# A change to a kernel

A Trainium2 kernel in raw Bass. Each change is traced through the code before it is run; then its result is given, and at the end why.

## The inputs

From the reference program:

~~~python
D_MODEL = 1024
BATCH = 1
SEQ = 512
DEPTH = 2
HEAD_DIM = 64
MLA_HEADS = 8
MLA_NOPE = 64
MLA_ROPE = 32
MLA_V = 64
MLA_Q_LORA = 384
MLA_KV_LORA = 256
ROPE_THETA = 10000.0
SWA_HEADS = 8
SWA_KV_HEADS = 2
SWA_WINDOW = 128
REL_BUCKETS = 32
REL_MAX_DIST = 128
FOX_HEADS = 16
D_FF = 4 * D_MODEL
D_PLE = 256
BLOCK_Q = 128
DN_ALPHA = (2 * DEPTH) ** 0.25
DN_BETA = (8 * DEPTH) ** -0.25
NORM_EPS = 1e-5
NEG_INF = -1e30
N_EVEN = (DEPTH + 1) // 2
N_ODD = DEPTH // 2
EVEN_SPLIT = (MLA_Q_LORA, MLA_KV_LORA, MLA_ROPE, SWA_HEADS * HEAD_DIM,
              SWA_KV_HEADS * HEAD_DIM, SWA_KV_HEADS * HEAD_DIM)
EVEN_IN = MLA_Q_LORA + MLA_KV_LORA + MLA_ROPE + (SWA_HEADS + 2 * SWA_KV_HEADS) * HEAD_DIM
EVEN_MIX = MLA_HEADS * MLA_V + SWA_HEADS * HEAD_DIM
ODD_SPLIT = (FOX_HEADS * HEAD_DIM, FOX_HEADS * HEAD_DIM, FOX_HEADS * HEAD_DIM, FOX_HEADS)
ODD_IN = 3 * FOX_HEADS * HEAD_DIM + FOX_HEADS
ODD_MIX = FOX_HEADS * HEAD_DIM
DEPTH_2 = 1
CHUNK = 64
N_BRANCH = 4
def setup_inputs(seed=0):
    out = dict(first_inputs(seed))
    for name, value in second_inputs(seed + 1).items():
        if name != "x":
            out[name + "_2"] = value
    return out
def setup_inputs(seed=0):
    import zlib
    import numpy as np
    out = dict(_drawn_inputs(seed))
    spreads = {}
    factors = {'ev_q_norm': 8.0,
     'ev_kv_norm': 8.0,
     'ev_sinks': 59.196,
     'ple_b_gate': 5.858,
     'norm_mem_2': 4.621,
     'rel_bias': 3.662,
     'hgrn_norm_2': 4.006,
     'pool_scale_2': 2.9}
    for name, (base, spread) in spreads.items():
        noise = np.random.default_rng([zlib.crc32(name.encode()), seed]).standard_normal(out[name].shape)
        drawn = base * np.exp(spread * noise) if base else spread * noise
        out[name] = __import__('jax').numpy.asarray(drawn.astype(out[name].dtype))
    for name, factor in factors.items():
        out[name] = (out[name] * factor).astype(out[name].dtype)
    return out
~~~

## The kernel

This version passes the check below. Parts that the changes do not touch are left out, as marked.

~~~python
import itertools
import math
from contextlib import ExitStack
import numpy as np
import concourse.bass as bass
from concourse import mybir
F32, F32R, BF16, I32 = mybir.dt.float32, mybir.dt.float32r, mybir.dt.bfloat16, mybir.dt.int32
ALU, ACT, AX = mybir.AluOpType, mybir.ActivationFunctionType, mybir.AxisListType
P = 128
T = 512
D = 1024
DT = D // P
# ... lines 13 to 15 left out
NMEM = 256
# ... lines 17 to 61 left out
        assert (sem, key) not in self.found, (sem, key)
        self.found[sem, key] = self.now[sem]
    def value(self, sem, key):
        return self.known[sem, key] if self.known is not None else 1
# ... lines 66 to 71 left out
def program(nc, known, t):
    cnt = Counts(known)
    ctx = ExitStack()
    with ctx:
        sem = {n: ctx.enter_context(nc.semaphore(n)) for n in SEMS}
# ... lines 77 to 81 left out
        PB = [ctx.enter_context(nc.psum_tensor(f"PB{i}", [P, T], F32)) for i in range(8)]
# ... lines 83 to 96 left out
        XH = sb("XH", [P, DT, T], F32R)
        XL = sb("XL", [P, DT, T], F32R)
        acc_at = top[0]
        ACC = sb("ACC", [P, DT, T], F32)
# ... lines 101 to 123 left out
        CQH = region("CQH", [P, 3, T], F32R)
        CQL = region("CQL", [P, 3, T], F32R)
        CKH = region("CKH", [P, 2, T], F32R)
        CKL = region("CKL", [P, 2, T], F32R)
# ... lines 128 to 187 left out
        MV = region("MV", [P, 2, NMEM], F32)
# ... lines 189 to 195 left out
        IQ = region("IQ", [P, 4, T], F32)
# ... lines 197 to 234 left out
        PZ = at("PZ", [P, 2, 528], F32, acc_at)
        PA = at("PA", [P, 2, 528], F32, acc_at + 4224)
        PBf = at("PBf", [P, 2, 528], F32, acc_at + 8448)
        PO = at("PO", [P, 2, T], F32, zone2 + 18432)
        CNT = at("CNT", [P, 2, T], F32, zone2)
# ... lines 240 to 273 left out
        def wait(eng, name, key):
            eng.wait_ge(sem[name], cnt.value(name, key))
        def done(ins, name, key):
            ins.then_inc(sem[name], 1)
            cnt.note(name, key)
# ... lines 279 to 285 left out
        def evac_of(eng, m):
            eng.wait_ge(evac[m % 2], m // 2 + 1)
# ... lines 288 to 314 left out
        def lin_parts(pe, st, tiles, rh, rl, m=P, n=T, k0=0, mo=0, i=0, per=0, perm=0, before=None):
# ... lines 316 to 367 left out
        def pe_scores(pe, kind, g, qb):
            ns = [item(kind, 2 * g + e, qb) for e in range(2)]
            ks = keys(kind, qb)
            lo = (ks[0] - qb + 1) * P if kind == "swa" else 0
# ... lines 372 to 374 left out
            for e in range(2):
                if ns[e] >= 2:
                    wait(pe, score_read(ns[e] - 2), ns[e] - 2)
# ... lines 378 to 387 left out
            for e in range(2):
                q, k, _ = operands(kind, 2 * g + e)
# ... lines 390 to 409 left out
        def pe_values(pe, kind, g):
# ... lines 411 to 413 left out
            if kind == "fox":
                pe.wait_ge(sem["misc_free"], cnt.value("misc_free", ("vp", g)))
            if kind == "swa" and g == 0:
                pe.wait_ge(sem["misc_free"], cnt.value("misc_free", "vs"))
            if kind == "mla":
                pe.wait_ge(sem["misc_free"], cnt.value("misc_free", ("v4", g)))
# ... lines 420 to 423 left out
            for c, (j, q0, q1) in enumerate(parts):
                first = c == 0
                if kind == "swa":
                    first = q0 not in seen
# ... lines 428 to 431 left out
                for e in range(2):
                    x = pe.matmul(PB[6][e * 64:e * 64 + 64, q0 * P:q1 * P], vs[e](j), PT[:, e, j, q0 * P:q1 * P], start=first, stop=lastp)
            done(x, "pv", gp)
        def nothing(c):
            pass
        def steps_of(kinds, n_pairs):
            return [(kind, g, qb) for kind in kinds for g in range(n_pairs) for qb in range(TT)]
        def pe_attend(pe, kinds, n_pairs, between=nothing, start=None):
            steps = steps_of(kinds, n_pairs)
            pe_scores(pe, *steps[0])
            if start:
                start()
            for c, (kind, g, qb) in enumerate(steps):
                if c + 1 < len(steps):
                    pe_scores(pe, *steps[c + 1])
                if qb == 0 and c:
                    pe_values(pe, *steps[c - 1][:2])
                pe_transposes(pe, kind, g, qb)
                between(c)
            pe_values(pe, *steps[-1][:2])
        def dve_max(dve, kind, g, qb):
            for e in range(2):
# ... lines 454 to 458 left out
                if kind in ("swa", "fox"):
                    lo = (ks[0] - qb + 1) * P if kind == "swa" else 0
                    if n >= 2:
                        wait(dve, exp_read(n - 2), n - 2)
# ... lines 463 to 467 left out
                    bias = BIAS[:, h, lo:lo + w] if kind == "swa" else BC[:, g % 2, e, 0:w]
                    least = SINK[:, h:h + 1] if kind == "swa" else 3e38
                    done(dve.tensor_tensor_reduce(SW[:, e, lo:lo + w], PB[2 + e][:, lo:lo + w], bias, 1.0, least,
# ... lines 471 to 476 left out
        def act_exp(act, kind, g, qb, e):
# ... lines 478 to 484 left out
            if kind in ("swa", "fox"):
                lo = (ks[0] - qb + 1) * P if kind == "swa" else 0
                hi = 257 if kind == "swa" else w
                act.wait_ge(sem["biased"], cnt.value("biased", n))
                done(act.activation(PR[:, e, 0:hi - lo], SW[:, e, lo:hi], ACT.Exp, bias=st[:, 1:2], scale=-1.0,
# ... lines 490 to 494 left out
        def dve_normalise(dve, kind, g, qb):
            for e in range(2):
# ... lines 497 to 499 left out
                wait(dve, exp_read(n), n)
# ... lines 501 to 512 left out
        def out_parts(kind):
            if kind in ("dsa", "mem"):
                br = 2 if kind == "dsa" else 3
                return YHI[br], YLO[br]
            return {"swa": (OSH, OSL), "mla": (OMH, OML), "fox": (XH, XL)}[kind]
# ... lines 518 to 521 left out
            done(act.activation(out_parts(kind)[0][:, tile], PB[6][:], ACT.Copy), "o_hi", gp)
        def dve_out(dve, kind, pair):
            gp = pair_of(kind, pair)
            tile = pair
# ... lines 526 to 535 stand in the diff
                for e in range(2):
                    act_copy_transposed(act, kind, g, qb, e)
                    if c + 1 < len(steps):
                        act_exp(act, *steps[c + 1], e)
                between(c)
            act_out(act, *steps[-1][:2])
        def dve_attend(dve, kinds, n_pairs, between=nothing):
            steps = steps_of(kinds, n_pairs)
            dve_max(dve, *steps[0])
            for c, (kind, g, qb) in enumerate(steps):
                dve_normalise(dve, kind, g, qb)
                if c + 1 < len(steps):
                    dve_max(dve, *steps[c + 1])
                if qb == 0 and c:
                    dve_out(dve, *steps[c - 1][:2])
                between(c)
            dve_out(dve, *steps[-1][:2])
        def pe_misc(pe, k, fn):
            if misc_order[k] > 0:
                pe.wait_ge(sem["misc_free"], cnt.value("misc_free", misc_keys[misc_order[k] - 1]))
            done(fn(), "misc", k)
        def small_bank_free(eng, k):
            if misc_order[k] > 0:
                eng.wait_ge(sem["misc_free"], cnt.value("misc_free", misc_keys[misc_order[k] - 1]))
        def ln_pe(pe, key):
            def mean():
                pe.wait_ge(sem["sum7"], cnt.value("sum7", (key, DT - 2)))
                pe.matmul(PB[7][:], ONES[:], SUM1, start=True, stop=False)
                evac_of(pe, M_LN[key] + DT - 1)
# ... lines 565 to 570 left out
        def rsqrt_act(act, key, width, eps, n=T, bufs=None):
            r = (bufs or (RS, TMP, VT))[0]
            act.wait_ge(sem["misc"], cnt.value("misc", ("var", key)))
# ... lines 574 to 576 left out
        def rsqrt_dve(dve, key, width, eps, n=T, bufs=None):
            r, v, q = bufs or (RS, TMP, VT)
            dve.wait_ge(sem["rs_ln"], cnt.value("rs_ln", key))
            done(dve.tensor_scalar(v[:, 0:n], PB[7][:, 0:n], 1.0 / width, eps, ALU.mult, ALU.add), "misc_free", ("var", key))
            dve.wait_ge(sem["rs_exp"], cnt.value("rs_exp", key))
            done(dve.tensor_tensor(q[:, 0:n], r[:, 0:n], r[:, 0:n], ALU.mult), "chain_d", ("n1", key))
            dve.wait_ge(sem["misc_free"], cnt.value("misc_free", ("var", key)))
# ... lines 584 to 589 left out
        def square_of(act, key, j):
            evac_of(act, M_LN[key] + j)
# ... lines 592 to 611 left out
        def ln_act(act, key, b):
            act.wait_ge(sem["misc"], cnt.value("misc", ("mean", key)))
# ... lines 614 to 622 left out
            for j in range(DT):
                act.wait_ge(sem["norm"], cnt.value("norm", (key, j)))
                done(act.activation(XH[:, j], ACC[:, j], ACT.Identity, bias=VEC[:, b + j:b + j + 1]), "x_hi", (key, j))
        def ln_pool(pool, key, b):
            sum2 = SUM2[key[:3]]
            for j in range(1, DT - 1):
                evac_of(pool, M_LN[key] + j)
# ... lines 630 to 642 left out
        def ln_dve(dve, key, g, b):
# ... lines 644 to 654 left out
            done(dve.scalar_tensor_tensor(PB[6][:], PB[7][:], 1.5, RS[:], ALU.add, ALU.mult), "misc_free", ("mean", key))
            dve.wait_ge(sem["misc_free"], cnt.value("misc_free", ("mean", key)))
# ... lines 657 to 689 left out
        misc_keys += [
# ... lines 691 to 693 left out
                     ("var", "mixpre"), "mv", ("pw", 0), ("pw", 1), "iwt", "svt",
# ... lines 695 to 711 left out
        M_MQ = 0
        M_IN = 2
        M_OUT = M_IN + 12 + 16 + 16 + 48 + 2 + 8
        M_OUT += 1 + 24 + 8 + 48 + 2 + 8
        M_MQ = M_OUT + 4
        M_GATE = {3: M_MQ + 12, 1: M_MQ + 28, 2: M_MQ + 56, 0: M_MQ + 72}
# ... lines 718 to 742 left out
        def _(sp):
# ... lines 744 to 762 left out
            def second_loads():
# ... lines 764 to 768 left out
                first = [2760, 2888, 1536, 1664, 2176, 2304, 2432, 2560, 2688, 2048, 1792, 1920]
                last = [512 + c * P for c in range(4)] + [c * P for c in range(4)] + [1024, 1152, 1280, 1408]
                def gate_loads(br):
# ... lines 772 to 788 left out
                        branch_load(3)
                        return
                    for i in range(4):
# ... lines 792 to 804 stand in the diff
                for c in last:
                    loadn(W[:, :, c:c + P], 8, P)
                sp.wait_ge(sem["topk"], cnt.value("topk", "mask"))
# ... lines 808 to 823 left out
            sp.wait_ge(sem["zeroed"], cnt.value("zeroed", "relb"))
# ... lines 825 to 849 left out
            sp.wait_ge(sem["misc_free"], cnt.value("misc_free", "bandv"))
            sp.dma_start(band_dram, BV).then_inc(sem["band_out"], 16)
            sp.dma_start(CST[:, 0:C_OH - C_ANTI], t["tab_a"][:, C_ANTI:C_OH]).then_inc(sem["small_in"], 16)
            sp.wait_ge(sem["zeroed"], cnt.value("zeroed", "vrow"))
# ... lines 854 to 916 left out
        def _(pool):
# ... lines 918 to 923 left out
            pool.wait_ge(sem["zeroed"], cnt.value("zeroed", "kr"))
# ... lines 925 to 933 left out
            def x_squares(j):
                pool.wait_ge(sem["sq2"], cnt.value("sq2", ("mixpre", j)))
# ... lines 936 to 938 left out
            def mem_sums(k):
                pool.wait_ge(sem["sq2"], cnt.value("sq2", ("mem", k)))
# ... lines 941 to 950 left out
            pool.wait_ge(sem["rn"], cnt.value("rn", ("mixpre", DT - 1)))
            done(pool.memset(PZ[:, :, 0:16], 0.0), "zeroed", "pz")
            done(pool.memset(TMP[:], 1.0), "zeroed", "tmp")
            pool.wait_ge(sem["zeroed"], cnt.value("zeroed", "tmp"))
# ... lines 955 to 990 left out
        def _(pe):
# ... lines 992 to 1009 left out
            for k in range(TT):
                pe.wait_ge(sem[f"x_in{k}"], 16)
                for j in range(DT):
                    if k == 0 and j == DT - 1:
                        pe.wait_ge(sem["misc_free"], cnt.value("misc_free", "bandv"))
# ... lines 1015 to 1022 left out
            def x_before(key):
                return lambda k: wait(pe, "x_lo", (key, k))
# ... lines 1025 to 1039 left out
            def mem_squares():
# ... lines 1041 to 1046 left out
                done(go(), "varb", "mem")
            def lin_pair(rh, rl, before):
                pair = [lin_parts(pe, st, [8], rh, rl, before=before), lin_parts(pe, st, [8], rh, rl, k0=1, mo=1)]
                for _ in itertools.zip_longest(*pair):
                    pass
                st.n += 2
                st.m += 2
            def second_pe():
                def mem_ready(k):
                    if k % 2:
                        pe.wait_ge(sem["misc_free"], cnt.value("misc_free", ("memt", k // 2)))
                    else:
                        pe.wait_ge(sem["r_lo"], cnt.value("r_lo", ("mem", k)))
# ... lines 1060 to 1063 left out
                def x_squares():
                    pe.wait_ge(sem["xsum"], cnt.value("xsum", DT - 2))
                    pe.matmul(PB[7][:], ONES[:], SUM1, start=True, stop=False)
                    pe.wait_ge(sem["sq2"], cnt.value("sq2", ("mixpre", DT - 1)))
                    return pe.matmul(PB[7][:], ONES[:], SQR[:, 1], start=False, stop=True)
                mem_kv(0)
                mem_kv(1)
                pe_misc(pe, ("var", "mixpre"), x_squares)
                mem_kv(2)
# ... lines 1073 to 1089 stand in the diff
                    if c in (2, 3):
                        pool_out(c - 2)
                    if c in (4, 5):
                        evac_of(pe, st.m - 1)
                        turn(("iwt", "svt")[c - 4], VT, 4)
                    if c < 7:
                        lin1(8, XH, XL)
                evac_of(pe, M_MQ + 1)
                evac_of(pe, M_MQ)
                pe.wait_ge(sem["misc_free"], cnt.value("misc_free", "mv"))
                pe_attend(pe, ("mem",), 2, mem_between, lambda: lin1(8, XH, XL))
# ... lines 1101 to 1120 left out
                def gate_parts(br, o):
# ... lines 1122 to 1124 left out
                    for k in range(DT):
                        pe.matmul(PB[m % 2][:], WH[:, n % 4, k], XH[:, k], start=k == 0, stop=False)
                        pe.matmul(PB[m % 2][:], WH[:, n % 4, k], XL[:, k], start=False, stop=False)
                        x = pe.matmul(PB[m % 2][:], WL[:, n % 4, k], XH[:, k], start=False, stop=k == DT - 1)
# ... lines 1129 to 1131 left out
                def gated(br):
                    for o in range(DT):
                        yield from gate_parts(br, o)
                        if o == 0:
                            if br == 1:
                                pe.wait_ge(sem["misc_free"], cnt.value("misc_free", ("pw", 1)))
                            else:
                                pe.wait_ge(sem["o_lo"], cnt.value("o_lo", pair_of("mem" if br == 3 else "dsa", 1)))
                        branch_out(br, o)
                        yield
                evac_of(pe, M_MQ + 8)
                evac_of(pe, M_MQ + 7)
# ... lines 1144 to 1146 left out
                for r in range(24):
# ... lines 1148 to 1151 left out
                    x = pe.matmul(PB[2 + r % 2][:, 0:(qb + 1) * P], IQ[rr, ih // 2, qb * P:qb * P + P], IK2[rr, 0:(qb + 1) * P], start=True, stop=True)
                    done(x, "ix", r)
                    next(fill)
                for _ in fill:
# ... lines 1156 to 1159 left out
                def hgrn_tiles():
                    for c in range(12):
                        yield from lin_parts(pe, st, [8], XH, XL)
                        st.n += 1
                        st.m += 1
                        if c in (9, 10):
                            evac_of(pe, st.m - 2)
# ... lines 1167 to 1179 stand in the diff
                q = 0
                fill = itertools.chain(gated(2), *(gate_parts(0, o) for o in range(6)))
                def level_fill(n):
                    for _ in range(n):
                        next(fill)
# ... lines 1185 to 1188 left out
                for lv in range(8):
                    wait(pe, "hg_x", (lv, 1)) if lv < 7 else wait(pe, "hg_small", "qk")
# ... lines 1191 to 1218 left out
                pe.wait_ge(sem["misc_free"], cnt.value("misc_free", ("hv", 1)))
# ... lines 1220 to 1232 left out
                for _ in fill:
                    pass
                def last_gate(o):
                    for _ in gate_parts(0, o):
# ... lines 1237 to 1251 left out
                lin_loop([8], 8, MGH, MGL, first=lambda k: wait(pe, "r_lo", ("merged", k)))
# ... lines 1253 to 1272 left out
                def y_turn(j):
                    pe.wait_ge(sem["z"], cnt.value("z", j))
                    wait(pe, *(("ot_in", j - 4) if j >= 4 else ("xt_in", j + 4)))
# ... lines 1276 to 1278 left out
                for c, n in enumerate(HID):
                    hb = sum(HID[:c])
                    if c == 0:
                        lin_pair(XH, XL, lambda k: wait(pe, "r_lo", ("ffnpre", k)))
                        for e in range(2):
                            lin1(8, XH, XL)
# ... lines 1285 to 1294 left out
                    if c == 0:
                        lin_loop([8, n - 8], 8, H2, L2, first=lambda k: pe.wait_ge(sem["hsp"], HP + hb + k + 1))
# ... lines 1297 to 1318 left out
            pe.wait_ge(sem["zeroed"], cnt.value("zeroed", "ones"))
# ... lines 1320 to 1352 left out
            def fill(events):
                for what, i in events:
# ... lines 1355 to 1378 left out
                    elif what == "kswap":
                        pe.wait_ge(sem["zeroed"], cnt.value("zeroed", "kr"))
# ... lines 1381 to 1426 left out
            def mlp(l):
                for half in range(2):
# ... lines 1429 to 1434 left out
                    lin_loop([8, 8], 8, HH, HL, first=lambda k: pe.wait_ge(sem["h_lo"], hb + k + 1))
# ... lines 1436 to 1508 left out
        def _(act):
# ... lines 1510 to 1514 left out
            act.wait_ge(sem["zeroed"], cnt.value("zeroed", "eps"))
# ... lines 1516 to 1530 left out
            def skip():
                hi_ahead(act, st)
                nxt()
# ... lines 1534 to 1539 left out
            def event(what, i):
# ... lines 1541 to 1556 left out
                elif what == "ukv":
                    step()
                    b, ub = st.bank(0)
                    if i == 0:
                        act.wait_ge(sem["misc"], cnt.value("misc", "vs"))
                    elif i % 2 == 0:
                        act.wait_ge(sem["misc"], cnt.value("misc", ("v4", i // 2 - 1)))
                    out_of_bank((K96[0:64, i], slice(0, 64), 1.0), (VT[i % 2 * 64:i % 2 * 64 + 64, :], slice(64, 128), 1.0))
                elif what == "var":
                    if i == "cq":
                        act.wait_ge(sem["zeroed"], cnt.value("zeroed", "eps"))
# ... lines 1568 to 1583 left out
            act_attend(act, ("swa", "mla"), 4, mixer_between)
            def split_loop(tiles, outs):
                with act.Fori(0, tiles // 4) as i:
                    for k in range(4):
                        hi_ahead(act, st, k, i, 4)
                st.n += tiles
# ... lines 1590 to 1611 left out
            def ple(l):
                def after(o):
# ... lines 1614 to 1616 left out
                    else:
                        if o >= 2:
                            act.wait_ge(sem["xsum"], cnt.value("xsum", max(o - 2, 1)))
                        done(act.activation(SQR[:, o % 2], X[:, o], ACT.Square), "sq2", ("mixpre", o))
                for what in PLE_TILES:
                    hi_ahead(act, st)
                    if isinstance(what, int):
# ... lines 1624 to 1633 left out
                        for k in MEM_TURNED.get(what, ()) if l == 1 else ():
                            act.wait_ge(sem["misc"], cnt.value("misc", ("memt", k)))
                            for j in range(2 * k, 2 * k + 2):
                                g = V2["norm_mem_2"] + j
                                done(act.activation(MH[:, j], PB[7][:, j % 2 * NMEM:(j % 2 + 1) * NMEM], ACT.Copy, scale=VEC2[:, g:g + 1]), "r_hi", ("mem", j))
                            done(act.activation(SQM[:, 2 * k:2 * k + 2], PB[7][:].rearrange("p (j n) -> p j n", n=NMEM), ACT.Square), "sq2", ("mem", k))
                    st.n += 1
                after(DT - 1)
            def copy_out(dst, parts=None, scale=1.0):
                step()
                b, ub = st.bank(0)
                for d, rows in (parts or [(dst, slice(0, P))]):
                    x = act.activation(d, PB[b][rows, 0:d.shape[-1]], ACT.Copy, scale=scale)
                x.then_inc(evac[b], 1)
                nxt()
# ... lines 1649 to 1655 left out
            def second_act():
                act.wait_ge(sem["zeroed"], cnt.value("zeroed", "eps6"))
                act.wait_ge(sem["varb"], cnt.value("varb", "mem"))
                done(act.activation(MRB[0][:], PB[6][:, 0:NMEM], ACT.Ln, bias=EPS6[:], scale=1.0 / D), "rs_ln", "mem")
                act.wait_ge(sem["rs_ln"], cnt.value("rs_ln", "mem"))
                done(act.activation(MRB[0][:], MRB[0][:], ACT.Exp, scale=-0.5), "rs_exp", "mem")
# ... lines 1662 to 1665 left out
                rsqrt_act(act, "mixpre", D, EPS6)
                for j in range(DT):
                    act.wait_ge(sem["rn"], cnt.value("rn", ("mixpre", j)))
                    done(act.activation(XH[:, j], ACC[:, j], ACT.Copy), "r_hi", ("mixpre", j))
                    if j in (0, 1):
                        hi_ahead(act, st)
                        nxt()
                for c in range(2):
# ... lines 1674 to 1680 stand in the diff
                    if c in (2, 3):
                        j = c - 2
                        act.wait_ge(sem["misc"], cnt.value("misc", ("pw", j)))
                        g = V2["pool_scale_2"] + j
                        done(act.activation(YHI[1][:, j], PB[7][:], ACT.Copy, scale=VEC2[:, g:g + 1]), "y_hi", ("pool", j))
                    if c == 3:
                        copy_out(None, [(VT[:], slice(0, P)), (IK2[0:64], slice(0, 64)), (IK2[64:128], slice(0, 64))])
                    if c == 4:
                        act.wait_ge(sem["misc"], cnt.value("misc", "iwt"))
                        copy_out(None, [(VT[:], slice(0, P)), (SK2[0:64], slice(0, 64)), (SK2[64:128], slice(0, 64))])
# ... lines 1691 to 1697 stand in the diff
                        hi_ahead(act, st)
                    lin_ready(act, st)
                    if at_ >= 2:
                        act.wait_ge(sem["merge"], cnt.value("merge", at_ - 2))
                    m = gate_bank(br, o)
                    act.activation(GTT[o % 2][:], PB[m % 2][:], ACT.Tanh, scale=0.5).then_inc(evac[m % 2], 1)
                    if o % 2 == 0:
                        st.n += 1
                    hi_ahead(act, st)
                    st.n += 1
                for r in range(24):
                    w = (r // 8 + 2) * P
# ... lines 1710 to 1717 stand in the diff
                    gate_act(1, o)
                st.m += 32
                def hgrn_logs(c):
# ... lines 1721 to 1723 left out
                        done(act.activation(FC[:], FC[:], ACT.Ln), "hg_e", "ln2")
                    if c == 14:
                        act.wait_ge(sem["hg_small"], cnt.value("hg_small", "scan"))
# ... lines 1727 to 1733 stand in the diff
                        elif k < 10:
                            act.wait_ge(sem["misc"], cnt.value("misc", ("hv", 0) if k == 9 else "svt"))
                            copy_out(VT[:])
                        else:
                            copy_out(HG[:, k - 10])
                        if k == 3:
                            evac_of(act, st.m - 1)
                            evac_of(act, st.m - 2)
# ... lines 1742 to 1748 left out
                        done(act.activation(KK[:], KK[:], ACT.Exp, scale=-1.0), "hg_e", "inv")
                    if c == 5:
                        hgrn_logs(9)
# ... lines 1752 to 1758 stand in the diff
                level_exp(0)
                gate_act(2, 0)
                for lv in range(7):
                    level_exp(lv + 1)
                    gate_act(2, lv + 1)
# ... lines 1764 to 1843 left out
                for j in range(DT):
                    act.wait_ge(sem["rn"], cnt.value("rn", ("ffnpre", j)))
                    done(act.activation(XH[:, j], PB[4 + j % 2][:], ACT.Copy), "r_hi", ("ffnpre", j))
# ... lines 1847 to 1898 left out
                act.wait_ge(sem["misc"], cnt.value("misc", "rms_tok"))
# ... lines 1900 to 1914 left out
            def project(j, part):
# ... lines 1916 to 1922 left out
                else:
                    if j:
                        act.wait_ge(sem["misc"], cnt.value("misc", ("vp", j - 1)))
# ... lines 1926 to 1943 left out
        def _(dve):
# ... lines 1945 to 1948 left out
            dve.wait_ge(sem["misc"], cnt.value("misc", "bandv"))
            done(dve.tensor_copy(BV, PB[7][0:8, 0:384]), "misc_free", "bandv")
# ... lines 1951 to 1970 left out
            def skip():
                lo_ahead(dve, st)
                nxt()
            def vectors():
                dve.wait_ge(sem["misc"], cnt.value("misc", "vec"))
                done(dve.tensor_copy(VEC[:], PB[7][:, 0:P]), "misc_free", "vec")
                dve.wait_ge(sem["misc"], cnt.value("misc", "vec2"))
                done(dve.tensor_copy(VEC2[:], PB[7][:, 0:64]), "misc_free", "vec2")
                dve.wait_ge(sem["misc_free"], cnt.value("misc_free", "vec2"))
# ... lines 1980 to 1989 left out
            def rotate(dst, swap_key, tmp, out_name, out_key):
                dve.wait_ge(sem["misc"], cnt.value("misc", swap_key))
                if last_turn:
                    wait(dve, *last_turn[-1])
                last_turn.append((out_name, out_key))
                done(dve.tensor_tensor(tmp[64:96, :], PB[7][64:96, :], SIN, ALU.mult), "misc_free", swap_key)
                done(dve.tensor_tensor(dst, dst, COS, ALU.mult), "chain_d", ("rc", swap_key))
                dve.wait_ge(sem["misc_free"], cnt.value("misc_free", swap_key))
                dve.wait_ge(sem["chain_d"], cnt.value("chain_d", ("rc", swap_key)))
                done(dve.tensor_tensor(dst, dst, tmp[64:96, :], ALU.add), out_name, out_key)
            def token_major(key, dst):
                dve.wait_ge(sem["misc"], cnt.value("misc", key))
                done(dve.tensor_copy(dst, PB[7][:].rearrange("p (j n) -> p j n", n=P)), "misc_free", key)
            def event(what, i):
# ... lines 2004 to 2034 left out
                elif what == "split":
                    for j in range(3) if i == "cq" else range(3, 5):
                        dve.wait_ge(sem["n_hi"], cnt.value("n_hi", j))
                        hi, lo = (CQH[:, j], CQL[:, j]) if j < 3 else (CKH[:, j - 3], CKL[:, j - 3])
# ... lines 2039 to 2054 left out
            for k in range(4):
                dve.wait_ge(sem["misc"], cnt.value("misc", ("bandt", k)))
                done(dve.tensor_scalar(BIAS[:, 2 * k:2 * k + 2, :], PB[7][:].rearrange("p (j n) -> p j n", n=256), -1.0, None, ALU.mult), "misc_free", ("bandt", k))
# ... lines 2058 to 2111 left out
            def ple(l):
# ... lines 2113 to 2117 left out
                for what in PLE_TILES:
                    lo_ahead(dve, st)
                    if isinstance(what, int):
                        o = what
                        evac_of(dve, st.m)
# ... lines 2123 to 2132 left out
                        for k in MEM_TURNED.get(o, ()) if l == 1 else ():
                            dve.wait_ge(sem["sq2"], cnt.value("sq2", ("mem", k)))
                            for j in range(2 * k, 2 * k + 2):
                                g = V2["norm_mem_2"] + j
                                dve.wait_ge(sem["r_hi"], cnt.value("r_hi", ("mem", j)))
                                x = dve.scalar_tensor_tensor(ML[:, j], PB[7][:, j % 2 * NMEM:(j % 2 + 1) * NMEM], VEC2[:, g:g + 1], MH[:, j].bitcast(F32), ALU.mult, ALU.subtract)
                                done(x, *(("misc_free", ("memt", k)) if j % 2 else ("r_lo", ("mem", j))))
# ... lines 2140 to 2180 left out
            def lows(key, src, hi, lo):
                for j in range(DT):
                    dve.wait_ge(sem["r_hi"], cnt.value("r_hi", (key, j)))
                    done(dve.tensor_tensor(lo[:, j], src[:, j], hi[:, j].bitcast(F32), ALU.subtract), "r_lo", (key, j))
# ... lines 2185 to 2192 left out
            def link(ins):
                chains[0] += 1
                done(ins, "chain_d", ("link", chains[0]))
                dve.wait_ge(sem["chain_d"], cnt.value("chain_d", ("link", chains[0])))
            def second_dve():
# ... lines 2198 to 2203 left out
                dve.wait_ge(sem["rs_ln"], cnt.value("rs_ln", "mem"))
                link(dve.tensor_scalar(MRB[1][:], PB[6][:, 0:NMEM], 1.0 / D, 1e-6, ALU.mult, ALU.add))
                dve.wait_ge(sem["rs_exp"], cnt.value("rs_exp", "mem"))
# ... lines 2207 to 2211 left out
                rsqrt_dve(dve, "mixpre", D, 1e-6)
                for j in range(DT + 1):
                    if j < DT:
                        g = V2["norm_mix_pre_2"] + j
                        done(dve.scalar_tensor_tensor(ACC[:, j], X[:, j], VEC2[:, g:g + 1], RS[:], ALU.mult, ALU.mult), "rn", ("mixpre", j))
                    if j:
                        dve.wait_ge(sem["r_hi"], cnt.value("r_hi", ("mixpre", j - 1)))
# ... lines 2219 to 2245 stand in the diff
                    if c < 4:
# ... lines 2247 to 2252 stand in the diff
                        g = V2["pool_scale_2"] + j
                        done(dve.scalar_tensor_tensor(YLO[1][:, j], PB[7][:], VEC2[:, g:g + 1], YHI[1][:, j].bitcast(F32), ALU.mult, ALU.subtract), "misc_free", ("pw", j))
                    if c == 4:
                        dve.wait_ge(sem["misc"], cnt.value("misc", "iwt"))
                        done(dve.tensor_scalar(IWT[:], blocks[:, :, 64:72], 8 ** -0.5, None, ALU.mult), "misc_free", "iwt")
                    if c == 5:
                        dve.wait_ge(sem["misc"], cnt.value("misc", "svt"))
                        done(dve.tensor_copy(SV[:], blocks[:, :, 64:128]), "misc_free", "svt")
                skip()
                dve_attend(dve, ("mem",), 2, mem_between)
                dve.wait_ge(sem["mem_in"], 48)
                def merge(br, o):
                    at_ = BRANCHES.index(br) * DT + o
                    evac_of(dve, gate_bank(br, o))
                    n = B_LAST[o] if br == 0 else N_GATE[br] + 3 * (o // 2) + 1
                    if o % 2:
# ... lines 2269 to 2275 left out
                    else:
                        m = branch_bank(br, o)
                        dve.scalar_tensor_tensor(gt, gt, 1.0, PB[m % 2][:], ALU.add, ALU.mult).then_inc(evac[m % 2], 1)
                        evac_of(dve, m)
# ... lines 2280 to 2283 left out
                dve.wait_ge(sem["misc_free"], cnt.value("misc_free", "iwt"))
                for r in range(24):
# ... lines 2286 to 2288 left out
                    dve.wait_ge(sem["ixr"], cnt.value("ixr", r))
                    if ih == 0:
                        done(dve.tensor_scalar(sc, PR[:, r % 2, 0:w], wt, None, ALU.mult), "ixs", r)
# ... lines 2292 to 2298 stand in the diff
                    link(dve.tensor_tensor(SC[:, qb - 1, qb * P:qb * P + P], SC[:, qb - 1, qb * P:qb * P + P], CHK[:], ALU.add))
                def select_round(r):
                    for qb in range(1, TT):
# ... lines 2302 to 2310 left out
                for c in range(2, 16):
                    for _ in range(min(2 - c % 2, 16 - rnd)):
# ... lines 2313 to 2325 left out
                def hgrn_prepare(c):
# ... lines 2327 to 2354 left out
                    elif c == 11:
                        dve.wait_ge(sem["zeroed"], cnt.value("zeroed", "restart"))
# ... lines 2357 to 2363 left out
                    elif c in (12, 13):
# ... lines 2365 to 2369 left out
                        for blk in range(0, 8, 2 * n):
                            for k in range(blk + n - 1, blk - 1, -1):
                                if k == blk + n - 1:
                                    link(dve.tensor_copy(OFF[:, lv, :, k], OFF[:, 0, :, k]))
                                else:
                                    link(dve.tensor_tensor(OFF[:, lv, :, k], OFF[:, 0, :, k], OFF[:, lv, :, k + 1], ALU.add))
# ... lines 2376 to 2382 stand in the diff
                    for k in PREPARED.get(c, ()):
                        hgrn_prepare(k)
                    if c >= 6:
                        dve.wait_ge(sem["misc"], cnt.value("misc", ("hv", c - 6)))
                        done(dve.tensor_copy(HV[:, :, (c - 6) * P:(c - 5) * P], blocks), "misc_free", ("hv", c - 6))
                dve_attend(dve, ("dsa",), 2, dsa_between)
# ... lines 2389 to 2439 left out
                for lv in range(9):
# ... lines 2441 to 2446 left out
                    if lv == 0:
                        dve.wait_ge(sem["zeroed"], cnt.value("zeroed", ("att", 3)))
# ... lines 2449 to 2461 left out
                def merged_low(o):
                    dve.wait_ge(sem["r_hi"], cnt.value("r_hi", ("merged", o)))
                    done(dve.tensor_tensor(MGL[:, o], MG[:, o], MGH[:, o].bitcast(F32), ALU.subtract), "r_lo", ("merged", o))
# ... lines 2465 to 2474 left out
                for j in range(DT):
# ... lines 2476 to 2481 left out
                    if j:
                        dve.wait_ge(evac[b], ub + 1)
                        if j == 1:
                            evac_of(dve, st.m - 1)
# ... lines 2486 to 2500 left out
                    done(dve.tensor_tensor(XL[:, j], PB[4 + j % 2][:], XH[:, j].bitcast(F32), ALU.subtract), "r_lo", ("ffnpre", j))
# ... lines 2502 to 2507 left out
                for j in range(DT):
# ... lines 2509 to 2511 left out
                    if j > 1:
                        dve.wait_ge(sem["r_lo"], cnt.value("r_lo", ("ffnpre", j - 2)))
# ... lines 2514 to 2616 left out
    for _ in range(2):
# ... lines 2618 to 2623 left out
~~~

## The check

Each version is built for the chip and then run in the instruction-level simulator with its race detector on. The run must end, and the outputs must be finite and agree with the reference within bounds. A version can fail by a data race, a semaphore race, a deadlock, NaN or inf, wrong values, a read of memory that it has not written, or a refusal by the build. The simulator fills memory that was never written with NaN and refuses most reads of bytes that still belong to an earlier tile.

## Change 1, to the kernel above

~~~diff
--- before.py
+++ after.py
@@ -526,10 +526,12 @@
             dve.wait_ge(sem["o_hi"], cnt.value("o_hi", gp))
             oh, ol = out_parts(kind)
             done(dve.tensor_tensor(ol[:, tile], PB[6][:], oh[:, tile].bitcast(F32), ALU.subtract), "o_lo", gp)
-        def act_attend(act, kinds, n_pairs, between=nothing):
+        def act_attend(act, kinds, n_pairs, between=nothing, start=None):
             steps = steps_of(kinds, n_pairs)
             for e in range(2):
                 act_exp(act, *steps[0], e)
+            if start:
+                start()
             for c, (kind, g, qb) in enumerate(steps):
                 if qb == 0 and c:
                     act_out(act, *steps[c - 1][:2])
@@ -792,13 +794,13 @@
                         gate_load(2 * i)
                         branch_load(i)
                         gate_load(2 * i + 1)
-                for c in first[:3]:
+                for c in first[:5]:
                     loadn(W[:, :, c:c + P], 8, P)
                 sp.wait_ge(sem["rn"], cnt.value("rn", ("mixpre", DT - 1)))
                 sp.dma_start(CNT[:], t["tab_b"][:, C_CNT:C_CNT + 2 * T].rearrange("p (a n) -> p a n", a=2)).then_inc(sem["pw_in"], 16)
                 for j in range(2):
                     sp.dma_start(PW[:, j], t["pool_w_2"][0, 2 * j:2 * j + 2].rearrange("e c d -> (e c) d")).then_inc(sem["pw_in"], 16)
-                for c in first[3:]:
+                for c in first[5:]:
                     loadn(W[:, :, c:c + P], 8, P)
                 gate_loads(3)
                 gate_loads(1)
@@ -1073,17 +1075,17 @@
                 mem_kv(3)
                 evac_of(pe, M_MQ - 2)
                 evac_of(pe, M_MQ - 1)
+                lin_pair(XH, XL, lambda k: wait(pe, "r_lo", ("mixpre", k)))
                 turn("mv", MVT, 4)
-                lin_pair(XH, XL, lambda k: wait(pe, "r_lo", ("mixpre", k)))
                 for c in range(2):
                     lin1(8, XH, XL)
-                pe.wait_ge(sem["pw_in"], 48)
                 def pool_out(j):
                     def go():
                         for e in range(2):
                             r = slice(e * 64, e * 64 + 64)
                             x = pe.matmul(PB[7][r], PW[r, j], PO[r, j], start=True, stop=True)
                         return x
+                    pe.wait_ge(sem["pw_in"], 48)
                     pe.wait_ge(sem["pooled"], cnt.value("pooled", j))
                     pe_misc(pe, ("pw", j), go)
                 def mem_between(c):
@@ -1167,13 +1169,16 @@
                             turn(("hv", c - 9), VT, 4)
                         yield
                 tiles = hgrn_tiles()
+                def dsa_start():
+                    for _ in range(8):
+                        next(tiles)
                 def dsa_between(c):
-                    for _ in range(12):
+                    for _ in range(11):
                         next(tiles)
                 pe.wait_ge(sem["topk"], cnt.value("topk", "mask"))
                 pe.wait_ge(sem["misc_free"], cnt.value("misc_free", "svt"))
                 pe.wait_ge(sem["ixr"], cnt.value("ixr", 23))
-                pe_attend(pe, ("dsa",), 2, dsa_between)
+                pe_attend(pe, ("dsa",), 2, dsa_between, dsa_start)
                 pe.wait_ge(sem["tabb_in"], 32)
                 pe.wait_ge(sem["ptev"], cnt.value("ptev", 159))
                 pe.wait_ge(sem["score_free"], cnt.value("score_free", 159))
@@ -1674,7 +1679,6 @@
                     copy_out(MQ[:, c], scale=-0.125)
                 for c in range(2):
                     copy_out(PZ[:, c, 16:528])
-                copy_out(IQ[:, 0])
                 def mem_between(c):
                     if c < 3:
                         copy_out(IQ[:, c + 1])
@@ -1691,7 +1695,7 @@
                     if c in (5, 6):
                         act.wait_ge(sem["pooled"], cnt.value("pooled", 1))
                         copy_out(SQ_[:, c - 5], scale=-0.125)
-                act_attend(act, ("mem",), 2, mem_between)
+                act_attend(act, ("mem",), 2, mem_between, lambda: copy_out(IQ[:, 0]))
                 def gate_act(br, o):
                     at_ = BRANCHES.index(br) * DT + o
                     if o % 2 == 0:
@@ -1710,8 +1714,8 @@
                     act.wait_ge(sem["ix"], cnt.value("ix", r))
                     wait(act, *(("ixs", r - 2) if r >= 2 else ("ptrans", 143)))
                     done(act.activation(PR[:, r % 2, 0:w], PB[2 + r % 2][:, 0:w], ACT.Relu, scale=0.125), "ixr", r)
-                    if r in (9, 18):
-                        gate_act(3, r // 9 - 1)
+                    if r in (8, 17):
+                        gate_act(3, r // 8 - 1)
                 for o in range(2, DT):
                     gate_act(3, o)
                 for o in range(DT):
@@ -1727,7 +1731,7 @@
                         done(act.activation(ACC[:, 0:4], ACC[:, 4:8], ACT.Tanh, scale=0.5), "hg_e", "tanh")
                 def dsa_between(c):
                     for k in range(12):
-                        if (8 * k + 7) // 12 != c:
+                        if (8 * k + 10) // 11 - 1 != c:
                             continue
                         if k < 8:
                             copy_out(ACC[:, k])
@@ -1752,7 +1756,7 @@
                     if c == 7:
                         hgrn_logs(14)
                 act.preload_act_table_set(LN_TABLE)
-                act_attend(act, ("dsa",), 2, dsa_between)
+                act_attend(act, ("dsa",), 2, dsa_between, lambda: copy_out(ACC[:, 0]))
                 def level_exp(lv):
                     act.wait_ge(sem["hg_d"], cnt.value("hg_d", (lv, 1)))
                     done(act.activation(EE[:], EE[:], ACT.Exp), "hg_e", lv)
@@ -2219,27 +2223,28 @@
                         done(dve.tensor_tensor(XL[:, j - 1], ACC[:, j - 1], XH[:, j - 1].bitcast(F32), ALU.subtract), "r_lo", ("mixpre", j - 1))
                     if j in (0, 1):
                         mem_scaled(MVT[:, j * NMEM:(j + 1) * NMEM])
-                    if j == 4:
-                        dve.wait_ge(sem["misc"], cnt.value("misc", "mv"))
-                        turned = PB[7][:].rearrange("p (c j n) -> p c j n", c=2, n=P)
-                        dve.tensor_copy(MV[:, :, 0:P], turned[:, 0])
-                        done(dve.tensor_copy(MV[:, :, P:2 * P], turned[:, 1]), "misc_free", "mv")
-                for c in range(4):
+                for c in range(2):
                     skip()
-                evac_of(dve, M_MQ + 3)
-                evac_of(dve, M_MQ + 2)
-                dve.wait_ge(sem["zeroed"], cnt.value("zeroed", "pz"))
-                dve.wait_ge(sem["pw_in"], 48)
-                link(dve.tensor_tensor(PA[:, :, 1:528], PZ[:, :, 1:528], PZ[:, :, 0:527], ALU.add))
-                link(dve.tensor_tensor(PBf[:, :, 3:528], PA[:, :, 3:528], PA[:, :, 1:526], ALU.add))
+                dve.wait_ge(sem["misc"], cnt.value("misc", "mv"))
+                turned = PB[7][:].rearrange("p (c j n) -> p c j n", c=2, n=P)
+                dve.tensor_copy(MV[:, :, 0:P], turned[:, 0])
+                done(dve.tensor_copy(MV[:, :, P:2 * P], turned[:, 1]), "misc_free", "mv")
+                for c in range(2):
+                    skip()
                 lo, up = slice(0, 64), slice(64, 128)
-                dve.tensor_tensor(PO[lo, 0], PA[lo, 0, 16:528], CNT[lo, 0], ALU.mult)
-                dve.tensor_tensor(PO[up, 0], PBf[up, 0, 16:528], CNT[up, 0], ALU.mult)
-                link(dve.tensor_tensor(PA[:, 1, 7:528], PBf[:, 1, 7:528], PBf[:, 1, 3:524], ALU.add))
-                link(dve.tensor_tensor(PBf[:, 1, 15:528], PA[:, 1, 15:528], PA[:, 1, 7:520], ALU.add))
-                dve.tensor_tensor(PO[lo, 1], PA[lo, 1, 16:528], CNT[lo, 1], ALU.mult)
-                link(dve.tensor_tensor(PO[up, 1], PBf[up, 1, 16:528], CNT[up, 1], ALU.mult))
-                for j in range(2):
+                def pool_means(j):
+                    if j == 0:
+                        evac_of(dve, M_MQ + 3)
+                        evac_of(dve, M_MQ + 2)
+                        dve.wait_ge(sem["zeroed"], cnt.value("zeroed", "pz"))
+                        dve.wait_ge(sem["pw_in"], 48)
+                        link(dve.tensor_tensor(PA[:, :, 1:528], PZ[:, :, 1:528], PZ[:, :, 0:527], ALU.add))
+                        link(dve.tensor_tensor(PBf[:, :, 3:528], PA[:, :, 3:528], PA[:, :, 1:526], ALU.add))
+                    else:
+                        link(dve.tensor_tensor(PA[:, 1, 7:528], PBf[:, 1, 7:528], PBf[:, 1, 3:524], ALU.add))
+                        link(dve.tensor_tensor(PBf[:, 1, 15:528], PA[:, 1, 15:528], PA[:, 1, 7:520], ALU.add))
+                    dve.tensor_tensor(PO[lo, j], PA[lo, j, 16:528], CNT[lo, j], ALU.mult)
+                    link(dve.tensor_tensor(PO[up, j], PBf[up, j, 16:528], CNT[up, j], ALU.mult))
                     done(dve.tensor_tensor(PO[:, j], PO[:, j], PZ[:, j, 16:528], ALU.subtract), "pooled", j)
                 blocks = PB[7][:].rearrange("p (j n) -> p j n", n=P)
                 def mem_between(c):
@@ -2247,6 +2252,8 @@
                         skip()
                     else:
                         nxt()
+                    if c < 2:
+                        pool_means(c)
                     if c in (2, 3):
                         j = c - 2
                         dve.wait_ge(sem["y_hi"], cnt.value("y_hi", ("pool", j)))
@@ -2292,7 +2299,7 @@
                     else:
                         dve.wait_ge(sem["ixs"], cnt.value("ixs", r - 1))
                         done(dve.scalar_tensor_tensor(sc, PR[:, r % 2, 0:w], wt, sc, ALU.mult, ALU.add), "ixs", r)
-                    if r in (10, 19):
+                    if r in (9, 18):
                         merge(3, r // 9 - 1)
                 dve.wait_ge(sem["ixs"], cnt.value("ixs", 23))
                 for qb in range(1, TT):
@@ -2376,7 +2383,7 @@
                             for k in range(blk + n + 1, blk + 2 * n):
                                 link(dve.tensor_tensor(OFF[:, lv, :, k], OFF[:, 0, :, k - 1], OFF[:, lv, :, k - 1], ALU.add))
                 PREPARED = {3: (0,), 4: (1, 5), 5: (6, 7, 8), 6: (10, 11), 7: (14,)}
-                LOWS = {0: (3,), 1: (4, 5), 2: (6,), 3: (7, 8), 4: (9,), 5: (10,), 6: (11,)}
+                LOWS = {0: (3,), 1: (4,), 2: (5,), 3: (6, 7), 4: (8,), 5: (9,), 6: (10, 11)}
                 def dsa_between(c):
                     for n in LOWS.get(c, ()):
                         lo_one(dve, N_W2 + n)
~~~

### Trace

1. Hunks, in order.
- `act_attend`: new `start`, called after the two `act_exp` of step 0.
- SP: `first[:3]` becomes `first[:5]` before the `rn` wait and the three `pw_in` DMAs (CNT, PW).
- PE: `lin_pair` moves before `turn("mv", MVT, 4)`; the `pw_in` wait moves into `pool_out`.
- PE: `dsa_start` runs 8 nexts, `dsa_between` 11 instead of 12.
- ACT: `copy_out(IQ[:, 0])` moves into the mem attend's start.
- ACT: `gate_act(3, ...)` at r 8, 17 instead of 9, 18; new index map for dsa copies; ACC[:,0] copied in start.
- DVE: the MV copy moves from j==4 to after two skips; pool averages split into `pool_means(0/1)` inside `mem_between`.
- DVE: merges at r 9, 18; new LOWS.

2. PE tile count in dsa. Old: 8 steps times 12 = 96 nexts for 12 tiles, so 8 each. New: 8 + 8*11 = 96. All tiles are still produced, with tile k finished at next 8(k+1). Step c covers nexts 9+11c to 19+11c.

3. Does ACT copy each tile in a step where PE has finished it? `(8 * k + 10) // 11 - 1` gives k=0: -1, done by start; k=1: 0; 2: 1; 3: 2; 4: 2; 5: 3; 6: 4; 7: 5; 8: 5; 9: 6; 10: 7; 11: 7. Tile 1 ends at next 16, step 0 (9..19). Tile 4 ends at 40, step 2 (31..41). Tile 8 ends at 72, step 5 (64..74). Tile 11 ends at 96, step 7. Each tile is copied exactly once and in order, so the `st` counts stay aligned.

4. Can PE stall for a bank that ACT frees only later? Tile k reuses the bank of k-2. Tile 2 starts at next 17, step 0, and needs copy 0: start. Tile 5 starts at 41, step 2, and needs copy 3: ACT step 2, whose tile ended at next 32. Tile 9 starts at 73, step 5, and needs copy 7, step 5, ended at 64. Tile 11 starts at 89, step 7, and needs copy 9, step 6. ACT reaches between(c) after transposes(c) and scores(c+1), both issued by PE before its between(c). No cycle.

5. Are the low halves in time? LOWS gives tile:step 3:0, 4:1, 5:2, 6:3, 7:3, 8:4, 9:5, 10:6, 11:6. PE starts tile 3 in step 1, 4 in 2, 5 in 2, 6 in 3, 7 in 4, 8 in 5, 9 in 5, 10 in 6, 11 in 7. Ties occur at 5, 6, 9 and 10. In DVE's between the lows come first, and what precedes them (`dve_normalise(c)`, `dve_max(c+1)`, `dve_out`) needs only PE work issued before between(c). Slots are four deep (`n % 4`): low 7 at step 3 needs tile 3, ended in step 2; low 11 at step 6 needs tile 7, ended at 64 in step 5. If ACT's high half runs three tiles ahead (its helper is left out), high 5 is at ACT step 1, high 9 at step 4 and high 11 at step 5, each before its low. All nine tiles 3 to 11 are still listed once.

6. The VT turns. PE turns hv0 after tile 9 (next 80, step 6), after `evac_of(pe, st.m - 2)`, tile 8's copy at ACT step 5. Copy 9 waits `misc` ("hv", 0), ACT step 6. DVE takes hv0 at c=6 and hv1 at c=7; hv1's turn is at next 88, step 7. The order is satisfiable and VT is not overwritten early.

7. Moving ACC copies earlier: k=0 to start, k=1 to step 0, k=4 to step 2. Do they hit bytes the selection still uses? PE waits `topk` "mask" before `pe_attend`, and the ACT copy waits for the tile, so everything DVE did before the mask is ordered. No printed dsa operand lies on ACC.

8. Gates: 8//8-1=0, 17//8-1=1 on ACT; 9//9-1=0, 18//9-1=1 on DVE. With 9 yields per output, gate 0 ends at r=7 and its branch at r=8; gate 1 at r=16 and 17. ACT at r=8 and 17 and DVE at 9 and 18 find them ready. A yield or two more could be absorbed, since ACT's PR and the index banks alternate by two. No deadlock.

9. mem start: PE already issued scores(0) and then `lin1`. ACT now does exp(0) first, then IQ0. exp(0) needs only scores(0) and the DVE maximum, which follows four skips. The skips need high halves up to the fourth copy, which ACT has issued. DVE's skip total before attend is still four.

10. PB[7] and mv. PE: var mixpre, then mv, then pw0, matching `misc_keys`. `turn` follows `lin_pair`, which waits r_lo mixpre up to 7; DVE issues all of these before its mv wait. DVE's first two skips may need tiles of `lin_pair` finished, not mv. PE's attend still waits `misc_free` "mv". It closes without a cycle.

11. A lost order: formerly DVE's j==4 wait for mv stood before rn 7, so `rn` (DT-1) also implied that PE had read MVT. SP's CNT and PW loads and Pool's PZ and TMP memsets use that wait. Does any of them lie on MVT? MVT's definition is left out, so this is not shown either way. PZ is at `acc_at`, CNT at `zone2`. ACT's MQ copies could likewise now overlap the mv turn, but MQ being on MVT is not shown.

12. SP order: five loads before the pw DMAs. The fifth needs a staging slot freed by earlier splits; DVE waits `pw_in` 48 only in `pool_means(0)`, after four skips and the skip of c=0. PE's `pw_in` wait is at c=2, before `pooled` 0. Earlier tile splits do not depend on `pw_in`, so no cycle.

13. pool_means data. c=0: PA, then PBf, each linked, PO[lo,0] from PA, PO[up,0] from PBf, linked. c=1 overwrites only PA[:,1] and PBf[:,1], while PO[.,0] used column 0; the PO[lo,1] and PO[up,1] sources equal the old ones. PO[lo,j] has no semaphore of its own, but the link on the later DVE instruction follows it in strict FIFO, the form already used for column 1. Values are unchanged. All are SBUF operands starting in equal quadrants.

14. PZ, PA and CNT now live past normalise(0), next to ACT's copies of PT and of IQ[:,1], IQ[:,2]. SQ_ at c 5, 6 waits `pooled` 1. IK2 and VT at c=3 follow normalise(2), which follows pool_means(1). YHI[1] and pw0 come at c=2 after `pooled` 0. PZ, PA and PBf are on ACC bytes; IQ is its own region. Whether CNT at `zone2` shares bytes with IQ or PT is in left-out lines.

15. Weighing: counts, banks and waits all close. The riskiest new access is the pool arithmetic reading PZ and CNT beside the attention; `pooled` 1 before SQ_ closes the visible part. What remains is the unseen placement of MVT and CNT, a possible race. The forecast is a pass.

Verdict before the run: it passes the check (chance of passing: 71 in 100).

### Result

The version deadlocked.

~~~text
DeadlockException: Deadlock detected!
simulate(): machine quiescent with 20 timeline(s) still parked — deadlock:
  core 0 I-12394: parked on SemWait { wait: SyncWait { sync_type: semaphore, id: 135, ant_name: Some("rowmax"), wait_mode: sem_ge_imm, wait_value: Some(33), wait_reg: None }, receive_overhead_ns: 8 }
  core 0 I-1352: parked on SemWait { wait: SyncWait { sync_type: semaphore, id: 218, ant_name: Some("hi_done3"), wait_mode: sem_ge_imm, wait_value: Some(59), wait_reg: None }, receive_overhead_ns: 35 }
[cut]
~~~

## Trying a fix

The printed part of the message, cut after two waits, shows `rowmax` short of 33 and `hi_done3` short of 59. If, as is likely, `rowmax` counts the 32 MLA rows first, 33 is ACT's first mem `act_exp`. From the `mixpre` loop on, before mem attention, DVE has two tiles in `mem_scaled`, four skips and the unchanged `skip()` ahead of `dve_attend`: seven. From its own `mixpre` loop on, ACT had two, four and `copy_out(IQ[:, 0])`: seven. The `start` lambda in the mem `act_attend` moved the last of these behind `act_exp`. DVE now waits for that high half before `dve_max`, while ACT waits for `dve_max`. Step 9 missed the fifth skip. A repair must let `dve_max` go first; a matching DVE `start` keeps ACT's new order. The dsa start has no such partner before DVE's attend.

~~~diff
--- before.py
+++ after.py
@@ -542,7 +542,9 @@
                 between(c)
             act_out(act, *steps[-1][:2])
-        def dve_attend(dve, kinds, n_pairs, between=nothing):
+        def dve_attend(dve, kinds, n_pairs, between=nothing, start=None):
             steps = steps_of(kinds, n_pairs)
             dve_max(dve, *steps[0])
+            if start:
+                start()
             for c, (kind, g, qb) in enumerate(steps):
                 dve_normalise(dve, kind, g, qb)
@@ -2266,6 +2268,5 @@
                         dve.wait_ge(sem["misc"], cnt.value("misc", "svt"))
                         done(dve.tensor_copy(SV[:], blocks[:, :, 64:128]), "misc_free", "svt")
-                skip()
-                dve_attend(dve, ("mem",), 2, mem_between)
+                dve_attend(dve, ("mem",), 2, mem_between, skip)
                 dve.wait_ge(sem["mem_in"], 48)
                 def merge(br, o):
~~~

PE issues the first scores before `lin1`, so `dve_max` can finish, ACT can run both exponentials and `copy_out(IQ[:, 0])`, and DVE's skip then finds its high half. The skip still stands before the first `mem_between`, so tile counts are unchanged. The remaining risk is a race that the deadlock hid: MVT is now read later beside the CNT load and the memsets, and the pool arithmetic runs beside attention. Those placements are not printed, which leaves moderate doubt. Chance of passing: 77 in 100.

The patched version passed the check.

The pass confirms that running `dve_max` before the last skip removes the deadlock; the patched version was not run on a chip. The patch cures the cycle and keeps every line of the change. It gives up DVE preparing that low half before the first mem maximum. Counting "two tiles in `mem_scaled`" guesses at a left-out body, and the bodies of `lo_ahead` and `hi_ahead` are left out too. The try's "A repair must let `dve_max` go first" is too strict: putting `copy_out(IQ[:, 0])` back ahead of ACT's first mem exponential would also break this cycle, but would undo that hunk (not run). No run tested the change's other hunks alone.

## Why change 1 failed

The rule comes from the code: on an in-order queue, a wait holds everything behind it. Before the change, ACT's fifth copy, with the high half issued in it, stood ahead of its first mem exponential, so DVE's fifth skip could safely stand ahead of its first maximum.

A chip would hang too (not run): the Trainium skill's page on debugging hangs names unsatisfiable semaphore waits as a cause.

The trace in hindsight. Step 9 went wrong. It visited the right place and correctly put exp(0) before IQ0, but closed with "DVE's skip total before attend is still four". The printed kernel has a fifth, immediately before `dve_attend(dve, ("mem",), 2, mem_between)`. Setting ACT's copies beside DVE's skips, five against five, would have shown it.

Step 12 repeats the error by placing `pool_means(0)` "after four skips and the skip of c=0"; there are five before c=0. Step 15's "counts, banks and waits all close" is false for the same reason. Step 8 rests on 9 yields per output, though the loop's yields are not all printed.

Steps 11 and 14 left possible overlaps of MVT and CNT open. The patched version has those lines unchanged and the race detector reported nothing there.

The dsa recount in steps 2, 3 and 5 holds. There the hook moves ACT's first copy earlier, out of step 0's `between`, not later, and the patched version keeps it.

To carry over. When a piece of one engine's work moves past a wait on a second engine, count that second engine's matching calls up to the point it signals from, including a lone call just before the loop, and check that none needs the moved work.
